# A change to a kernel

A Trainium2 kernel in Tile. Each change is traced through the code before it is run; then its result is given, and at the end why.

## The inputs

From the reference program:

~~~python
D_MODEL = 1024
BATCH = 1
SEQ = 2048
DEPTH = 1
CHUNK = 64
N_LEFT_CHUNKS = 8
HEAD_DIM = 64
D_ATT = 3 * D_MODEL // 8
D_RET = 3 * D_MODEL // 8
D_CONV = D_MODEL - D_ATT - D_RET
D_MIX = D_ATT + D_CONV + D_RET
H_ATT = D_ATT // HEAD_DIM
H_RET = D_RET // HEAD_DIM
CONV_K = 31
REL_CLIP = 128
D_FF = 4 * D_MODEL
D_PLE = 256
ROPE_THETA = 10000.0
EPS = 1e-6
SPLIT_SIZES = [D_ATT, D_ATT, D_ATT, 2 * D_CONV, D_RET, D_RET, D_RET, D_RET]
D_IN = sum(SPLIT_SIZES)
kernel_name = "hymba_style_chunk_causal_hybrid_trunk"
_first_inputs = setup_inputs
_narrow_inputs = setup_inputs
~~~

The reference program's inputs, by name, type and shape:

~~~text
x: float32 [1, 2048, 1024]
p: float32 [1, 1, 2048, 256]
norm_mix_g: float32 [1, 1024]
w_in: float32 [1, 1024, 3200]
qn_g: float32 [1, 64]
kn_g: float32 [1, 64]
rel_bias: float32 [1, 6, 257]
conv_w: float32 [1, 31, 256]
conv_b: float32 [1, 256]
conv_ln_g: float32 [1, 256]
conv_ln_b: float32 [1, 256]
conv_pw_w: float32 [1, 256, 256]
conv_pw_b: float32 [1, 256]
ret_gn_g: float32 [1, 384]
w_o: float32 [1, 1024, 1024]
norm_ffn_g: float32 [1, 1024]
w1: float32 [1, 1024, 4096]
w2: float32 [1, 4096, 1024]
norm_ple_g: float32 [1, 1024]
w_pg: float32 [1, 1024, 1024]
w_ple: float32 [1, 256, 1024]
~~~

## The kernel

This version passes the check below.

~~~python
import math
from contextlib import ExitStack
import numpy as np
import concourse.bass as bass
import concourse.tile as tile
from concourse import mybir
from concourse.masks import make_identity
from concourse._compat import with_exitstack
F32 = mybir.dt.float32
F32R = mybir.dt.float32r
AF = mybir.ActivationFunctionType
ALU = mybir.AluOpType
AX = mybir.AxisListType
P = 128
D = 1024
S = 2048
T = 512
NB = S // T
NT = T // P
KT = D // P
HD = 64
NH = 6
NPAIR = NH // 2
NTAP = 31
DC = 256
DFF = 4096
EPS = 1e-6
UNIT = 1024
HALF = 512
AHEAD = 2500
LATE = -1000
SQ = -150
AT, RT = (2, 4, 6), (3, 5, 7)
WOA = [(j, k) for ks in ((0, 1, 2, 3), (4, 5)) for j in range(2) for k in ks] + [(j, k) for j in range(2, KT) for k in range(6)]
@with_exitstack
def trunk(ctx, tc, a, out):
    nc = tc.nc
    V, A, G = nc.vector, nc.scalar, nc.gpsimd
    clk, posn = [0.0], [0.0]
    class PE:
        @staticmethod
        def matmul(o, x, y, start, stop):
            n = y.shape[-1]
            if y.dtype == F32R:
                clk[0] += max(n, 240) / 2200.0 * x.shape[0] / P
            else:
                clk[0] += max(4 * n * x.shape[-1] / P, 240) / 2200.0
            tc.keep_in_program_order(nc.tensor.matmul(o, x, y, start=start, stop=stop))
        @staticmethod
        def transpose(o, x, i):
            clk[0] += 240 / 2200.0
            tc.keep_in_program_order(nc.tensor.transpose(o, x, i))
    gp = ctx.enter_context(tc.tile_pool(name="gp", bufs=1))
    cpool = ctx.enter_context(tc.tile_pool(name="const", bufs=1))
    sp = ctx.enter_context(tc.tile_pool(name="sp", bufs=1))
    dram = ctx.enter_context(tc.tile_pool(name="dram", bufs=1, space=bass.MemoryType.DRAM))
    kept, seen = {}, {}
    ps = ctx.enter_context(tc.tile_pool(name="ps", bufs=1, space=bass.MemoryType.PSUM))
    def ctile(name, shape, src=None, dt=F32):
        t = cpool.tile(shape, dt, tag=name, name=name)
        if src is not None:
            nc.sync.dma_start(t, src)
        return t
    def stile(tag, bufs, shape, name=None, dt=F32):
        return sp.tile(list(shape), dt, tag=tag, name=name or tag, bufs=bufs)
    def rawt(name):
        return stile("raw", 2, [P, UNIT], name)
    def big(name, slot):
        return gp.tile([P, 8, T], F32R, tag=f"big{slot}", name=name, bufs=1)
    def anat(name):
        return stile("anat", 5, [P, 256], name)
    def rnat(name):
        return stile("rnat", 4, [P, 512], name)
    def etmp(name):
        return stile("et", 4, [P, 256], name)
    def tmp(name, n):
        return stile("t", 4, [P, n], name)
    def kv(name, shape=(P, 512), dt=F32):
        return stile("kv", 17, shape, name, dt)
    def cv(name, dt=F32, n=T):
        return stile("cv", 5, [P, n], name, dt)
    cnt = [0]
    def accb():
        return ps.tile([P, 512], F32, tag="acc", name="acc", bufs=2)
    def sb2(name):
        return ps.tile([P, 1024], F32, tag="s", name=name, bufs=2)
    def wide():
        cnt[0] += 1
        return accb() if cnt[0] % 4 < 2 else sb2("w")[:, :512]
    def rbank(name):
        return ps.tile([P, 512], F32, tag="r", name=name, bufs=1)
    def pob(name):
        return ps.tile([P, T], F32, tag="po", name=name, bufs=1)
    def f(t):
        return t.bitcast(F32)
    def wtile():
        return gp.tile([P, 2, 2, HALF], F32R, tag="w", name="w", bufs=6)
    def wsplit(w, x, n, eng):
        A.activation(w[:, 0, :n], x, AF.Copy)
        eng.tensor_tensor(w[:, 1, :n], x, f(w[:, 0, :n]), ALU.subtract)
    def wstage(key, u, n=HALF):
        d = kept[key] = dram.tile([P, 2, 2, n], F32, tag="k_" + key, name="k_" + key)
        nc.sync.dma_start(d, f(u)[:, :, :, :n])
    def wunit(name, i, n=HALF):
        key = name + "_".join(map(str, i))
        seen[key] = seen.get(key, 0) + 1
        with tc.high_priority(offset=AHEAD):
            u = wtile()
            if key in kept:
                nc.sync.dma_start(f(u)[:, :, :, :n], kept[key])
            else:
                raw = rawt("raw")
                nc.sync.dma_start(raw[:, : 2 * n], a[name][i])
                for c in range(2):
                    wsplit(u[:, c], raw[:, c * n : c * n + n], n, V)
        if key not in kept and seen[key] == (2 if name == "w2" else 1):
            wstage(key, u, n)
        return [u[:, 0], u[:, 1]]
    def wnat(name, p, n=HALF):
        ws = [w for i in range(4) for w in wunit(name, (p, i), n)]
        return lambda k: (ws[k][:, 0, :n], ws[k][:, 1, :n])
    def wstat(name, i):
        return blocks(wunit(name, (i,)))
    def blocks(ws):
        return lambda k: tuple(ws[k // 4][:, i, (k % 4) * P : (k % 4) * P + P] for i in range(2))
    def cost(n):
        return 3 * n / 2400.0
    def stream(name, *i):
        got = {}
        def blk(n):
            if n // 8 not in got:
                got.clear()
                got[n // 8] = wunit(name, (*i, n // 8))
            return tuple(got[n // 8][n % 8 // 4][:, s, (n % 4) * P : (n % 4) * P + P] for s in range(2))
        return blk
    def mm3s(o, x, y, start, stop):
        c = cost(o.shape[-1]) / 3
        PE.matmul(o, x[0], y[0], start=start, stop=False)
        yield c
        PE.matmul(o, x[0], y[1], start=False, stop=False)
        yield c
        PE.matmul(o, x[1], y[0], start=False, stop=stop)
    def gemm(items, nk, lag, lhs, rhs, n, evac):
        items = list(items)
        banks = {}
        for step in range((len(items) - 1) * lag + nk):
            for i, it in enumerate(items):
                k = step - i * lag
                if 0 <= k < nk:
                    if k == 0:
                        banks[i] = accb()
                    yield from mm3s(banks[i][:, :n], lhs(it, k), rhs(it, k), k == 0, k == nk - 1)
                    if k == nk - 1:
                        evac(it, banks.pop(i))
                    yield cost(n) / 3
    def tok(xh, xl, k0=0):
        return lambda t, k: (xh[:, k0 + k, t * P : t * P + P], xl[:, k0 + k, t * P : t * P + P])
    def rstd(o, var, n):
        G.tensor_tensor(o, var, nhalf[:, :n], ALU.pow)
    def split_tr(b, hi, lo, scale):
        A.activation(hi, b, AF.Copy, scale=scale)
        V.scalar_tensor_tensor(lo, b, scale, f(hi), ALU.mult, ALU.subtract)
    def stat_steps(w, nk, hi, lo, o, n):
        for k in range(nk):
            yield from mm3s(o, w(k), (hi(k), lo(k)), k == 0, k == nk - 1)
            yield cost(n) / 3
    def low_last(w, nk, hi, lo, o, n):
        c = cost(n) / 3
        for k in range(nk):
            for i in range(2):
                PE.matmul(o, w(k)[i], hi(k), start=(k + i == 0), stop=False)
                yield c
        for k in range(nk):
            PE.matmul(o, w(k)[0], lo(k), start=False, stop=(k == nk - 1))
            yield c
    def sumsq(halves, junk, ss, t):
        for j in range(2):
            A.activation(junk[j], halves[j], AF.Square, scale=1.0 / 32.0, accum_out=ss[:, 2 * t + j : 2 * t + j + 1])
    def meansq(ss, c=0, n=NT):
        v = ss[:, : 2 * NT].rearrange("p (t j) -> p t j", j=2)[:, c : c + n]
        o = ss[:, 2 * NT + c : 2 * NT + c + n]
        V.scalar_tensor_tensor(o, v[:, :, 1], EPS, v[:, :, 0], ALU.add, ALU.add)
        return o
    def rms_split(j, gidx, x, sq):
        h = cur["h"][j]
        g = ng[:, gidx, j : j + 1]
        A.activation(x[0][:, j], h, AF.Copy, scale=g)
        V.scalar_tensor_tensor(x[1][:, j], h, g, f(x[0][:, j]), ALU.mult, ALU.subtract)
        with tc.high_priority(offset=SQ):
            if j == 0:
                A.activation(sq, h, AF.Square)
            else:
                q = tmp("q", T)
                A.activation(q, h, AF.Square)
                V.tensor_tensor(sq, sq, q, ALU.add)
    def rms_rstd(r):
        b = rbank("ms")
        sq = cur["sq"]
        for t in range(NT):
            PE.matmul(b[:, t : t + 1], sq[:, t * P : t * P + P], ones, start=True, stop=True)
        v = stile("rms", 2, [P, 2 * NT])
        V.tensor_scalar(v[:, :NT], b[:, :NT], 1.0 / D, EPS, ALU.mult, ALU.add)
        rstd(v[:, NT:], v[:, :NT], NT)
        yield
        bcast(v[:, NT:], r)
        yield
    def bcast(v, r):
        b = rbank("rb")
        for t in range(NT):
            PE.transpose(b[:, t * P : t * P + P], v[:, t : t + 1].to_broadcast([P, P]), ident)
        A.activation(r, b[:, :T], AF.Copy)
    cur = {}
    W = dict(qk=5.0, st=4.5, ts=2.0, vo=1.6, r0=3.5, r1=2.4, r2=1.8, r3=11, c1=5.0, c2=4.0, c3=0.6)
    def xnorm(blk):
        xh, xl = big("xh", 0), big("xl", 1)
        cur["x"] = xh, xl
        tk = slice(blk * T, blk * T + T)
        ss = stile("xss", 1, [P, 44])
        def stats(t):
            x = [rnat("xs") for _ in range(2)]
            with tc.high_priority(offset=AHEAD):
                for j in range(2):
                    nc.sync.dma_start(x[j], a["x"][blk * T + t * P : blk * T + t * P + P, j * 512 : j * 512 + 512])
            sumsq(x, x, ss, t)
        for k in range(KT):
            raw = rnat("xraw") if blk else kv("xraw")
            with tc.high_priority(offset=AHEAD):
                nc.sync.dma_start(raw, a["xT"][k][:, tk])
            split_tr(raw, xh[:, k], xl[:, k], ng[:, 0, k : k + 1])
            if blk == 0:
                with tc.high_priority(offset=LATE):
                    q = tmp("q", T) if k else kv("sq0")
                    A.activation(q, raw, AF.Square)
                    if k:
                        V.tensor_tensor(sq, sq, q, ALU.add)
                    else:
                        sq = q
            yield
        r = ss[:, 12:16]
        if blk:
            for t in range(NT):
                stats(t)
                yield
            rstd(r, meansq(ss), NT)
        else:
            b = rbank("ms")
            for t in range(NT):
                PE.matmul(b[:, t : t + 1], sq[:, t * P : t * P + P], ones, start=True, stop=True)
            V.tensor_scalar(ss[:, 8:12], b[:, :NT], 1.0 / D, EPS, ALU.mult, ALU.add)
            rstd(r, ss[:, 8:12], NT)
        rk = ss[:, 16:40].rearrange("p (t n) -> p t n", n=NH)
        V.tensor_tensor(rk, kdec.unsqueeze(1).to_broadcast([P, NT, NH]),
                        r.unsqueeze(2).to_broadcast([P, NT, NH]), ALU.mult)
        rh = ss[:, 40:44]
        V.tensor_scalar(rh, r, 0.5, None, ALU.mult)
        cur["r"], cur["rk"], cur["rh"] = r, rk, rh
        yield
    def conv_proj(blk):
        xh, xl = cur["x"]
        hi, lo = (lambda k: xh[:, k]), (lambda k: xl[:, k])
        gls = []
        def sigmoid(b):
            sig = tmp("sig", T)
            V.tensor_tensor(sig, b, cur["R"], ALU.mult)
            A.activation(sig, sig, AF.Tanh, scale=0.5)
            V.scalar_tensor_tensor(sig, sig, 1.0, cur["R"], ALU.add, ALU.mult)
            return sig
        def glu(c, b, sig):
            gl = cv("gl", n=T + NTAP - 1)
            V.tensor_copy(gl[:, : NTAP - 1], hist[:, c])
            V.scalar_tensor_tensor(gl[:, NTAP - 1 :], b, 0.5, sig, ALU.mult, ALU.mult)
            V.tensor_copy(hist[:, c], gl[:, T:])
            gls.append(gl)
        if blk == 0:
            ss = [sb2("cvp") for _ in range(2)]
            bs = [s[:, i * 512 : i * 512 + 512] for s in ss for i in range(2)]
            for k in range(KT):
                u = cur["w"][k // 2][:, k % 2]
                for i in range(4):
                    w = tuple(u[:, x, i * P : i * P + P] for x in range(2))
                    yield from mm3s(bs[i], w, (hi(k), lo(k)), k == 0, k == KT - 1)
                    yield cost(T) / 3
        else:
            for c in range(2):
                if c == 0:
                    cur["R"] = cv("R")
                    bcast(cur["r"], cur["R"])
                b = accb()
                yield from stat_steps(wstat("wc", 2 * c), KT, hi, lo, b, T)
                sig = sigmoid(b)
                b = accb()
                yield from stat_steps(wstat("wc", 2 * c + 1), KT, hi, lo, b, T)
                glu(c, b, sig)
        def rest():
            if blk == 0:
                cur["R"] = cv("R")
                bcast(cur["r"], cur["R"])
                yield
                for c in range(2):
                    glu(c, bs[2 * c + 1], sigmoid(bs[2 * c]))
            ys = []
            with tc.high_priority(offset=LATE):
                for c in range(2):
                    gl = gls[c]
                    y = cv("y")
                    V.tensor_scalar(y, gl[:, :T], cw[:, c, 0:1], cvec[:, 0, c : c + 1], ALU.mult, ALU.add)
                    for j in range(1, NTAP):
                        V.scalar_tensor_tensor(y, gl[:, j : j + T], cw[:, c, j : j + 1], y, ALU.mult, ALU.add)
                    ys.append(y)
            cur["ys"] = ys
            yield
        if blk:
            for _ in rest():
                pass
        else:
            cur["rest"] = rest
    def load_pw():
        cur["pw"] = pww = ctile("pww", [P, 2, 2 * DC], dt=F32R)
        raw = tmp("pwraw", 512)
        nc.sync.dma_start(raw, a["pw"])
        A.activation(pww[:, 0], raw, AF.Copy)
        V.tensor_tensor(pww[:, 1], raw, f(pww[:, 0]), ALU.subtract)
        yield
    def consts():
        for t, n in ((gng, "ret_gn_g"), (geps, "geps"), (gstate, "gstate")):
            nc.sync.dma_start(t, a[n])
        yield
    def conv_mix():
        ys, pww = cur["ys"], cur["pw"]
        mh, ml = mix()
        z = [cv("z") for _ in range(2)]
        for u in range(2):
            b = rbank("cvt")
            b2 = b.rearrange("p (t n) -> p t n", n=DC)
            s6 = stile("s6", 2, [P, 20])
            for i in range(2):
                t = 2 * u + i
                for c in range(2):
                    PE.transpose(b2[:, i, c * P : c * P + P], ys[c][:, t * P : t * P + P], ident)
            for i in range(2):
                V.bn_stats(s6[:, 6 * i : 6 * i + 6], b2[:, i])
                V.bn_aggr(s6[:, 12 + 2 * i : 14 + 2 * i], s6[:, 6 * i : 6 * i + 6])
            mv = s6[:, 12:16].rearrange("p (t c) -> p t c", c=2)
            V.tensor_scalar(s6[:, 16:18], mv[:, :, 1], EPS, None, ALU.add)
            rstd(s6[:, 18:20], s6[:, 16:18], 2)
            for i in range(2):
                V.tensor_scalar(z[u][:, i * DC : i * DC + DC], b2[:, i], s6[:, 12 + 2 * i : 13 + 2 * i],
                                s6[:, 18 + i : 19 + i], ALU.subtract, ALU.mult)
            yield W["c1"], 5.0
        hl = []
        for c in range(2):
            b = rbank("cvb")
            for t in range(NT):
                PE.transpose(b[:, t * P : t * P + P], z[t // 2][:, (t % 2) * DC + c * P : (t % 2) * DC + c * P + P], ident)
            u = tmp("u", T)
            A.activation(ys[c], b, AF.Tanh, bias=cvh[:, 1, c : c + 1], scale=cvh[:, 0, c : c + 1])
            A.activation(u, b, AF.Identity, bias=cvh[:, 1, c : c + 1], scale=cvh[:, 0, c : c + 1])
            V.scalar_tensor_tensor(ys[c], ys[c], 1.0, u, ALU.add, ALU.mult)
            yh, yl = cv("yh", F32R), cv("yl", F32R)
            A.activation(yh, ys[c], AF.Copy)
            V.tensor_tensor(yl, ys[c], f(yh), ALU.subtract)
            hl.append((yh, yl))
            yield W["c2"], 3.0
        yield W["c3"]
        for c in range(2):
            b = rbank("cpw")
            w = lambda k: tuple(pww[:, i, k * DC + c * P : k * DC + c * P + P] for i in range(2))
            for k in range(2):
                for _ in mm3s(b, w(k), hl[k], k == 0, k == 1):
                    pass
            bias = cvec[:, 3, c : c + 1]
            A.activation(mh[:, c], b, AF.Identity, bias=bias)
            V.scalar_tensor_tensor(ml[:, c], b, bias, f(mh[:, c]), ALU.add, ALU.subtract)
            yield W["c2"]
    def att_proj(p):
        xh, xl = cur["x"]
        r = cur["r"]
        nats = [None] * NT
        v = kv("v", (P, NT, P))
        cur["an", p], cur["v", p] = nats, v
        def evac(t, b):
            n = anat("an")
            raw, sq = etmp("qk"), etmp("sq")
            rt = r[:, t : t + 1]
            A.activation(raw, b[:, :256], AF.Copy, scale=rt)
            A.activation(v[:, t], b[:, 256:384], AF.Copy, scale=rt)
            A.activation(sq, raw, AF.Square)
            ss = stile("ass", 4, [P, 12])
            V.tensor_reduce(ss[:, 0:4], sq.rearrange("p (g d) -> p g d", d=HD), AX.X, ALU.add)
            V.tensor_scalar(ss[:, 4:8], ss[:, 0:4], 1.0 / HD, EPS, ALU.mult, ALU.add)
            rstd(ss[:, 8:12], ss[:, 4:8], 4)
            V.tensor_tensor(n.rearrange("p (g d) -> p g d", d=HD), raw.rearrange("p (g d) -> p g d", d=HD),
                            ss[:, 8:12].unsqueeze(2).to_broadcast([P, 4, HD]), ALU.mult)
            nats[t] = n
        rhs = wnat("wa", p, 384)
        yield from gemm(range(NT), KT, 5, tok(xh, xl), lambda t, k: rhs(k), 384, evac)
    def mix():
        if "m" not in cur:
            cur["m"] = big("mh", 2), big("ml", 3)
        return cur["m"]
    def att_mix(p):
        nats, v = cur["an", p], cur["v", p]
        kprev, vprev = kvc[p]
        hs = slice(0, HD), slice(HD, P)
        q = [kv("q", dt=F32R) for _ in range(2)]
        k = [kv("k", dt=F32R) for _ in range(2)]
        b = sb2("qkT")
        for j in range(2):
            for t in range(NT):
                PE.transpose(b[:, j * T + t * P : j * T + t * P + P], nats[t][:, j * P : j * P + P], ident)
        for j, (x, gain) in enumerate(((q, qg), (k, kg))):
            split_tr(b[:, j * T : j * T + T], x[0], x[1], gain[:, 0:1])
        yield W["qk"]
        rs = stile("rs", 2, [P, 16])
        bias = []
        for h in range(2):
            bt = stile("bias", 2, [P, 640])
            with tc.high_priority(offset=200):
                nc.sync.dma_start(bt, a["bias"][2 * p + h])
            bias.append(bt)
        po = pob("po")
        def scores(t):
            x = slice(t * P, t * P + P)
            ss = [sb2("sc") for _ in range(2)]
            c0 = t * P if kprev is not None else 512
            c1 = 512 + (t + 1) * P
            segs = [(k, 0, 512, c1 - 512)]
            if kprev is not None:
                segs.append((kprev, c0, c0, 512 - c0))
            for kk, ko, so, n in segs:
                for i, (a_, b_) in enumerate(((0, 0), (0, 1), (1, 0))):
                    for h in range(2):
                        PE.matmul(ss[h][:, so : so + n], q[a_][hs[h], x], kk[b_][hs[h], ko : ko + n],
                                  start=(i == 0), stop=(i == 2))
            n = c1 - c0
            out = []
            for h, s in enumerate(ss):
                pt = tmp("pt", 640)
                nm = stile("nm", 3, [P, 1])
                V.tensor_tensor_reduce(pt[:, :n], s[:, c0:c1], bias[h][:, 640 - n :], -1.0, 3e38,
                                       ALU.add, ALU.min, nm[:, 0:1])
                A.activation(pt[:, :n], pt[:, :n], AF.Exp, bias=nm[:, 0:1], scale=-1.0,
                             accum_out=rs[:, 2 * t + h : 2 * t + h + 1])
                out.append((s, pt, c0 // P, n // P))
            return out
        def trans(t, h, s, pt, g0, nch):
            n = nch * P
            for c in range(nch):
                PE.transpose(s[:, c * P : c * P + P], pt[:, c * P : c * P + P], ident)
            pT = tmp("pT", 640)
            if h == 0:
                A.activation(pT[:, :n], s[:, :n], AF.Copy)
            else:
                V.tensor_copy(pT[:, :n], s[:, :n])
            return pT
        def values(t, pT, g0, nch):
            for c in range(nch):
                g = g0 + c
                vv = vprev[:, g] if g < 4 else v[:, g - 4]
                for h in range(2):
                    hr = slice(h * HD, h * HD + HD)
                    PE.matmul(po[hr, t * P : t * P + P], vv[:, hr], pT[h][:, c * P : c * P + P],
                              start=(c == 0), stop=(c == nch - 1))
        sc = []
        def both(t):
            sc[:] = scores(t)
            return clk[0] + W["st"]
        rdy = both(0)
        pT = span = None
        for t in range(NT):
            yield rdy - clk[0]
            if t:
                values(t - 1, pT, *span)
            pT = [trans(t, h, *sc[h]) for h in range(2)]
            span = sc[0][2:]
            yield W["ts"]
            if t < NT - 1:
                rdy = both(t + 1)
        V.reciprocal(rs[:, 8:16], rs[:, 0:8])
        rb = tmp("rb", T).rearrange("p (t n) -> p t n", n=P)
        V.tensor_copy(rb.rearrange("p t (h d) -> p (t h) d", d=HD),
                      rs[:, 8:16].unsqueeze(2).to_broadcast([P, 8, HD]))
        yield W["vo"]
        b = sb2("rT")
        for i in range(NT):
            PE.transpose(b[:, i * P : i * P + P], rb[:, i], ident)
        rT = tmp("rT", T)
        A.activation(rT, b[:, :T], AF.Copy)
        values(NT - 1, pT, *span)
        yield 0
        kvc[p] = k, v
        mh, ml = mix()
        V.tensor_tensor(rT, po, rT, ALU.mult)
        A.activation(mh[:, AT[p]], rT, AF.Copy)
        V.tensor_tensor(ml[:, AT[p]], rT, f(mh[:, AT[p]]), ALU.subtract)
        yield 0
    def ret_proj(blk, p):
        xh, xl = cur["x"]
        r, rk = cur["r"], cur["rk"]
        if p == 0:
            cs = cur["cs"] = stile("cs", 1, [P, NT, 96])
            with tc.high_priority(offset=200):
                nc.sync.dma_start(cs, a["rope"][blk])
        cs = cur["cs"]
        nats = [None] * NT
        cur["rn", p] = nats
        def evac(t, b):
            n = rnat("rn")
            raw, rb = etmp("rqk"), etmp("rb")
            rt = r[:, t : t + 1]
            A.activation(raw, b[:, :256], AF.Copy, scale=rt)
            for h in range(2):
                x = slice(256 + h * HD, 256 + h * HD + HD)
                A.activation(n[:, x], b[:, x], AF.Copy, scale=rk[:, t, 2 * p + h : 2 * p + h + 1])
            A.activation(n[:, 384:], b[:, 384:], AF.Copy, scale=cur["rh"][:, t : t + 1])
            bc = lambda x, m: x.unsqueeze(1).to_broadcast([P, m, 32])
            r4 = raw.rearrange("p (g s d) -> p g s d", s=2, d=32)
            b4 = rb.rearrange("p (g s d) -> p g s d", s=2, d=32)
            V.tensor_tensor(b4[:, :, 0], r4[:, :, 1], bc(cs[:, t, 32:64], 4), ALU.mult)
            V.tensor_tensor(b4[:, :, 1], r4[:, :, 0], bc(cs[:, t, 64:], 4), ALU.mult)
            V.tensor_tensor(n[:, :256].rearrange("p (g d) -> p g d", d=32), raw.rearrange("p (g d) -> p g d", d=32),
                            bc(cs[:, t, :32], 8), ALU.mult)
            V.tensor_tensor(n[:, :256], n[:, :256], rb, ALU.add)
            e = etmp("e")[:, :P]
            A.activation(e, n[:, 384:], AF.Tanh)
            V.scalar_tensor_tensor(n[:, 384:], e, 1.0, n[:, 384:], ALU.add, ALU.mult)
            nats[t] = n
        rhs = wnat("wr", p)
        yield from gemm(range(NT), KT, 5, tok(xh, xl), lambda t, k: rhs(k), 512, evac)
    def ret_mix(p):
        ns = cur["rn", p]
        hrs = slice(0, HD), slice(HD, P)
        now, nxt = st[p]
        rm = stile("rm", 1, [P, 2, P])
        nc.sync.dma_start(rm, a["rmask"][:, 2 * p : 2 * p + 2])
        st[p].reverse()
        b = rbank("rkv")
        for t in range(NT):
            for h, hr in enumerate(hrs):
                PE.matmul(b[hr, t * P + h * HD : t * P + h * HD + HD], ns[t][:, P + h * HD : P + h * HD + HD],
                          ns[t][:, 256 + h * HD : 256 + h * HD + HD], start=True, stop=True)
        states = [now] + stm + [nxt]
        for t in range(NT):
            for hr in hrs:
                V.scalar_tensor_tensor(states[t + 1][hr, hr], states[t][hr, hr], gstate[hr, p : p + 1],
                                       b[hr, t * P + hr.start : t * P + hr.stop], ALU.mult, ALU.add)
        yield W["r0"], 3.5
        b = rbank("rqT")
        for t in range(NT):
            PE.transpose(b[:, t * P : t * P + P], ns[t][:, :P], ident)
        qT = stile("rq", 1, [P, T])
        for h, hr in enumerate(hrs):
            V.tensor_copy(qz[hr, :, h], b[hr].rearrange("p (t n) -> p t n", n=P))
        A.activation(qT, b, AF.Copy)
        yield W["r1"], 2.4
        b = rbank("rkT")
        for t in range(NT):
            PE.transpose(b[:, t * P : t * P + P], ns[t][:, P : 2 * P], ident)
        kT = stile("ro", 1, [P, T], "rk")
        A.activation(kT, b, AF.Copy)
        yield W["r1"], 2.4
        at = stile("rat", 1, [P, NT, 2 * P])
        mask = rm.rearrange("p h n -> p (h n)").unsqueeze(1).to_broadcast([P, 2, 2 * P])
        for u in range(2):
            b = rbank("rsc")
            for i in range(2):
                t = 2 * u + i
                PE.matmul(b[:, i * 256 : i * 256 + 256], kT[:, t * P : t * P + P],
                          qz[:, t].rearrange("p h n -> p (h n)"), start=True, stop=True)
            V.tensor_tensor(at[:, 2 * u : 2 * u + 2], b.rearrange("p (t n) -> p t n", n=256), mask, ALU.mult)
            yield W["r2"]
        b = rbank("rout")
        for t in range(NT):
            PE.matmul(b[:, t * P : t * P + P], qT[:, t * P : t * P + P], states[t], start=True, stop=False)
            for h in range(2):
                PE.matmul(b[:, t * P + h * HD : t * P + h * HD + HD], at[:, t, h * P : h * P + P],
                          ns[t][:, 256 + h * HD : 256 + h * HD + HD], start=False, stop=(h == 1))
        o = stile("ro", 1, [P, T])
        A.activation(o, b, AF.Copy)
        g6 = stile("g6", 1, [P, 80])
        mv = g6[:, 48:64].rearrange("p (g c) -> p g c", c=2)
        for g in range(8):
            V.bn_stats(g6[:, 6 * g : 6 * g + 6], o[:, g * HD : g * HD + HD])
            V.bn_aggr(g6[:, 48 + 2 * g : 50 + 2 * g], g6[:, 6 * g : 6 * g + 6])
        V.tensor_tensor(g6[:, 64:72].rearrange("p (t h) -> p t h", h=2), mv[:, :, 1].rearrange("p (t h) -> p t h", h=2),
                        geps[:, 2 * p : 2 * p + 2].unsqueeze(1).to_broadcast([P, NT, 2]), ALU.add)
        rstd(g6[:, 72:80], g6[:, 64:72], 8)
        o3 = o.rearrange("p (g d) -> p g d", d=HD)
        V.tensor_tensor(o3, o3, mv[:, :, 0].unsqueeze(2).to_broadcast([P, 8, HD]), ALU.subtract)
        V.tensor_tensor(o3, o3, g6[:, 72:80].unsqueeze(2).to_broadcast([P, 8, HD]), ALU.mult)
        for t in range(NT):
            x = slice(t * P, t * P + P)
            V.tensor_tensor(o[:, x], o[:, x], ns[t][:, 384:], ALU.mult)
        yield W["r3"]
        mh, ml = mix()
        b = rbank("roT")
        for t in range(NT):
            PE.transpose(b[:, t * P : t * P + P], o[:, t * P : t * P + P], ident)
        split_tr(b, mh[:, RT[p]], ml[:, RT[p]], gng[:, p : p + 1])
        yield 0
    def wo_a(blk):
        mh, ml = mix()
        tk = slice(blk * T, blk * T + T)
        h = cur["h"] = [kv("h") for _ in range(KT)]
        with tc.high_priority(offset=AHEAD):
            for j in range(KT):
                nc.sync.dma_start(h[j], a["xT"][j][:, tk])
        w = stream("w_oa")
        banks = {}
        for i, (j, k) in enumerate(WOA):
            if k == 0:
                banks[j] = accb()
            yield from mm3s(banks[j], w(i), (mh[:, k], ml[:, k]), k == 0, k == 5)
            if k == 5:
                with tc.high_priority(offset=60):
                    V.tensor_tensor(h[j], h[j], banks.pop(j), ALU.add)
            yield cost(T) / 3
    def wo_b():
        mh, ml = mix()
        h = cur["h"]
        x = cur["x2"] = big("xh", 0), big("xl", 1)
        sq = cur["sq"] = rnat("sq")
        cur["r2"] = None
        w = stream("w_ob")
        for j in range(KT):
            b = wide()
            for k in range(2):
                yield from mm3s(b, w(2 * j + k), (mh[:, 6 + k], ml[:, 6 + k]), k == 0, k == 1)
                if k == 1:
                    with tc.high_priority(offset=60):
                        V.tensor_tensor(h[j], h[j], b, ALU.add)
                    rms_split(j, 1, x, sq)
                yield cost(T) / 3
        del cur["m"]
    def norm2():
        r = cv("r2")
        for _ in rms_rstd(r):
            yield
        cur["r2"] = r
    def ffn1(g):
        hid = cur["hid", g] = big("hid", 2 + g % 2)
        xh, xl = cur["x2"]
        held = []
        def evac(j, b):
            r = tmp("r", T)
            s = tmp("s", T)
            V.scalar_tensor_tensor(r, b, 0.0, cur["r2"], ALU.max, ALU.mult)
            A.activation(hid[:, j], r, AF.Square)
            A.activation(s, r, AF.Square)
            V.tensor_tensor(hid[:, 4 + j], s, f(hid[:, j]), ALU.subtract)
        for j in range(4):
            b = wide()
            steps = (low_last if g == j == 0 else stat_steps)(wstat("w1", 4 * g + j), KT, lambda k: xh[:, k], lambda k: xl[:, k], b, T)
            for c in steps:
                while held and cur["r2"] is not None:
                    evac(*held.pop(0))
                yield c
            held.append((j, b))
        while held:
            evac(*held.pop(0))
    def ffn2(g, last):
        h, hid = cur["h"], cur["hid", g]
        if last:
            x = cur["x3"] = big("xh", 0), big("xl", 1)
            sq = cur["sq"] = cv("sq")
        w = stream("w2", g)
        for j in range(KT):
            b = wide()
            for k in range(4):
                yield from mm3s(b, w(4 * j + k), (hid[:, k], hid[:, 4 + k]), k == 0, k == 3)
                if k == 3:
                    V.tensor_tensor(h[j], h[j], b, ALU.add)
                    if last:
                        rms_split(j, 2, x, sq)
                yield cost(T) / 3
    def late():
        x = cur["x3"] = big("xh", 2), big("xl", 3)
        sq = cur["sq"] = rnat("sq")
        for j in range(KT):
            rms_split(j, 2, x, sq)
            yield
    def late_rstd():
        cur["r3"] = stile("ro", 1, [P, T], "r3")
        yield from rms_rstd(cur["r3"])
    def ple_load(blk):
        pt = cur["pt"] = []
        with tc.high_priority(offset=AHEAD):
            for k in range(2):
                raw = tmp("praw", T)
                nc.sync.dma_start(raw, a["pT"][k][:, blk * T : blk * T + T])
                ph, pl = f(rnat("ph")).bitcast(F32R), f(rnat("pl")).bitcast(F32R)
                A.activation(ph, raw, AF.Copy)
                V.tensor_tensor(pl, raw, f(ph), ALU.subtract)
                pt.append((ph, pl))
        yield
    def gate(blk, half):
        xh, xl = cur["x3"]
        h = cur["h"]
        tk = slice(blk * T, blk * T + T)
        pt = cur["pt"]
        w = stream("w_g", half)
        held = []
        for i in range(4):
            j = 4 * half + i
            end = blk == NB - 1 and j == KT - 1
            ws = [w(10 * i + k) for k in range(10)]
            for x in (slice(0, T // 2), slice(T // 2, T)) if end else (slice(0, T),):
                n = x.stop - x.start
                gt = tmp("gate", T)[:, :n]
                o = None
                for k in (*range(2), *range(2, 10)) if j == 0 else (*range(2, 10), *range(2)):
                    if k == 0:
                        o = e = sb2("ple")[:, :n]
                    elif k == 2:
                        o = b = accb()[:, :n]
                    y = pt[k] if k < 2 else (xh[:, k - 2], xl[:, k - 2])
                    yield from mm3s(o, ws[k], (y[0][:, x], y[1][:, x]), k in (0, 2), k in (1, 9))
                    if k == 9:
                        V.tensor_tensor(gt, b, cur["r3"][:, x], ALU.mult)
                        A.activation(gt, gt, AF.Tanh, scale=0.5)
                    if k == (9 if j == 0 else 1):
                        V.scalar_tensor_tensor(gt, gt, 1.0, e, ALU.add, ALU.mult)
                        V.scalar_tensor_tensor(h[j][:, x], gt, 0.5, h[j][:, x], ALU.mult, ALU.add)
                        held.append((out[j * P : j * P + P, blk * T + x.start : blk * T + x.stop], h[j][:, x]))
                    if held and (end or k == 6):
                        nc.sync.dma_start(*held.pop())
                    yield cost(n) / 3
        while held:
            nc.sync.dma_start(*held.pop())
    kvc = [(None, None)] * NPAIR
    ng_ = DFF // 512
    segs, start = [], {}
    total = [0.0]
    def seg(name, gen, c):
        start[name] = (total[0], c)
        segs.append(gen)
        total[0] += c
    cP, cA = 32 * cost(512), 32 * cost(384)
    for b in range(NB):
        seg(("conv", b), lambda b=b: conv_proj(b), cP)
        if b:
            for half in range(2):
                seg(("gate", b - 1, half), lambda b=b, half=half: gate(b - 1, half), cP + 8 * cost(512))
        for p in range(NPAIR):
            seg(("ap", b, p), lambda p=p: att_proj(p), cA)
            seg(("rp", b, p), lambda b=b, p=p: ret_proj(b, p), cP)
        seg(("woa", b), lambda b=b: wo_a(b), 48 * cost(512))
        seg(("wob", b), wo_b, 16 * cost(512))
        seg(("g1", b, 0), lambda: ffn1(0), cP)
        for g in range(ng_):
            if g + 1 < ng_:
                seg(("g1", b, g + 1), lambda g=g: ffn1(g + 1), cP)
            seg(("g2", b, g), lambda b=b, g=g: ffn2(g, g == ng_ - 1 and b == NB - 1), cP)
    for half in range(2):
        seg(("gate", NB - 1, half), lambda half=half: gate(NB - 1, half), cP + 8 * cost(512))
    tasks = []
    AS, RS, RT0, CS, CE, RE, LE, LF, NE, NF, GE, GF, AS0, CS0, CE0 = 0.4, 0.35, 0.09, 0.4, 0.5, 0.95, 0.4, 0.7, 0.4, 0.55, 0.16, 0.22, 0.4, 0.5, 0.5
    def at(name, frac):
        s, c = start[name]
        return s + frac * c
    def spread(n, t0, t1):
        return [t0 + (t1 - t0) * i / (n - 1) for i in range(n)]
    def place(gen, ts):
        tasks.append([ts, gen, None])
    chains = [[], [], []]
    rfree = [0.0]
    slow = [1.0]
    def chain(i, gen, start, end):
        chains[i].append([start, end, gen, None, 0.0])
    L = NB - 1
    place(load_pw, [at(("ap", 0, 0), 0.5)])
    place(lambda: first, [at(("conv", 0), 0.9)])
    place(lambda: cur["rest"](), [at(("ap", 0, 0), 0.03), at(("ap", 0, 0), 0.07)])
    place(consts, [at(("rp", 0, 0), 0.3)])
    for b in range(NB):
        if b:
            place(lambda b=b: xnorm(b), spread(13, at(("g2", b - 1, 6), 0.05), at(("g2", b - 1, 7), 0.95)))
            place(late, spread(8, at(("conv", b), 0.01), at(("conv", b), LE)))
            place(lambda b=b: ple_load(b - 1), [at(("conv", b), 0.3)])
            place(late_rstd, [at(("conv", b), LF), at(("conv", b), LF + 0.28)])
        if b:
            chain(2, conv_mix, at(("ap", b, 1), 0.6), at(("rp", b, 2), 0.9))
        else:
            chain(2, conv_mix, at(("ap", b, 2), 0.1), at(("rp", b, 2), 0.9))
        for p in range(NPAIR):
            nxt = ("rp", b, p + 1) if p < 2 else ("wob", b)
            chain(0, lambda p=p: att_mix(p), at(("rp", b, p), AS if b or p else AS0), at(nxt, AS if p < 2 else 0.0))
            chain(1, lambda p=p: ret_mix(p), at(("ap", b, p + 1), RS) if p < 2 else at(("woa", b), RT0),
                  at(nxt, RE if p < 2 else 0.0))
        place(norm2, [at(("g1", b, 0), NE), at(("g1", b, 0), NF)])
    place(lambda: ple_load(L), [at(("g2", L, 7), 0.0)])
    place(late_rstd, [at(("gate", L, 0), GE), at(("gate", L, 0), GF)])
    def advance(pos):
        posn[0] = pos
        slow[0] = 1.2 if pos < at(("woa", 0), 0.0) else 1.0
        for t in list(tasks):
            while t[0] and t[0][0] <= pos:
                t[0].pop(0)
                if t[2] is None:
                    t[2] = t[1]()
                next(t[2], None)
            if not t[0]:
                for _ in t[2]:
                    pass
                tasks.remove(t)
        for c in chains:
            while c and c[0][0] <= pos:
                t = c[0]
                if t[1] > pos and clk[0] < (t[4] if c is chains[0] else max(t[4], rfree[0])):
                    break
                if t[3] is None:
                    t[3] = t[2]()
                try:
                    d = next(t[3])
                    d, r = d if isinstance(d, tuple) else (d, 2.0)
                    t[4] = clk[0] + d * slow[0] + 0.01
                    if c is not chains[0]:
                        rfree[0] = clk[0] + r * slow[0]
                except StopIteration:
                    c.pop(0)
    with tc.high_priority(offset=AHEAD):
        nhalf = ctile("nhalf", [P, 8])
        G.memset(nhalf, -0.5)
        ng = ctile("ng", [P, 3, KT])
        ident = ctile("ident", [P, P])
        make_identity(nc, ident)
        ones = ctile("ones", [P, 1])
        A.activation(ones, nhalf[:, 0:1], AF.Copy, scale=-2.0)
        kdec = ctile("kdec", [P, NH], a["kdec"])
    first = xnorm(0)
    with tc.high_priority(offset=4 * AHEAD):
        nc.sync.dma_start(ng, a["norm_g"])
    cur["w"] = []
    for k in range(KT):
        c = k % 2
        if c == 0:
            raw, u = rawt("raw"), wtile()
            cur["w"].append(u)
        x = raw[:, c * HALF : c * HALF + HALF]
        with tc.high_priority(offset=2 * AHEAD):
            if k == 0:
                nc.sync.dma_start(x, a["wk"][k])
            next(first)
            if k:
                nc.sync.dma_start(x, a["wk"][k])
            wsplit(u[:, c], x, HALF, V)
    qg = ctile("qg", [P, 1], a["qn_g"])
    V.tensor_scalar(qg, qg, HD ** -0.5, None, ALU.mult)
    kg = ctile("kg", [P, 1], a["kn_g"])
    cw = ctile("cw", [P, 2, NTAP], a["conv_w"])
    cvec = ctile("cvec", [P, 4, 2], a["cvec"])
    cvh = ctile("cvh", [P, 2, 2])
    V.tensor_scalar(cvh, cvec[:, 1:3], 0.5, None, ALU.mult)
    gng = ctile("gng", [P, NPAIR])
    geps = ctile("geps", [P, NH])
    gstate = ctile("gstate", [P, NPAIR])
    hist = ctile("hist", [P, 2, NTAP - 1])
    G.memset(hist, 0.0)
    qz = ctile("qz", [P, NT, 2, P])
    G.memset(qz, 0.0)
    st = []
    for p in range(NPAIR):
        st.append([ctile(f"st{p}{i}", [P, P]) for i in range(2)])
        for x in st[p]:
            G.memset(x, 0.0)
    stm = [ctile(f"stm{i}", [P, P]) for i in range(NT - 1)]
    for x in stm:
        G.memset(x, 0.0)
    pos = 0.0
    for gen in segs:
        for c in gen():
            pos += c
            advance(pos)
    advance(1e9)
def _consts():
    pos = np.arange(S, dtype=np.float32)
    inv = np.float32(10000.0) ** (-np.arange(0, HD, 2, dtype=np.float32) / np.float32(HD))
    ang = pos[:, None] * inv[None, :]
    cs = np.concatenate([np.cos(ang), -np.sin(ang), np.sin(ang)], axis=1).astype(np.float32)
    rope = cs.reshape(NB, NT, P, 96).transpose(0, 2, 1, 3)
    g = 1.0 - 2.0 ** (-5.0 - np.arange(NH, dtype=np.float64))
    lg = np.log(g)
    n = np.arange(P)
    k_, q_ = n[:, None], n[None, :]
    same = (k_ // 64) == (q_ // 64)
    dist = np.where(same, np.abs(q_ - k_), q_ - k_)
    keep = same | (q_ > k_)
    ex = dist - (q_ + 1) - (127 - k_)
    mask = np.where(keep[:, None, :], np.exp(lg[None, :, None] * ex[:, None, :]), 0.0)
    qd = np.exp(lg[None, :] * (n[:, None] + 1)) / 8.0
    kd = np.exp(lg[None, :] * (127 - n[:, None]))
    gst = np.repeat(np.exp(lg * P).reshape(NPAIR, 2).T, HD, axis=0)
    c = lambda x: np.ascontiguousarray(x, dtype=np.float32)
    return dict(rope=c(rope), rmask=c(mask), kdec=c(kd), geps=c(EPS / (qd * qd)), gstate=c(gst))
def _layout(i):
    c = np.ascontiguousarray
    o = {}
    o["x"] = i["x"][0]
    o["pT"] = c(i["p"][0, 0].T).reshape(2, P, S)
    o["xT"] = c(i["x"][0].T).reshape(KT, P, S)
    o["norm_g"] = c(np.stack([i["norm_mix_g"][0], i["norm_ffn_g"][0], i["norm_ple_g"][0]]).reshape(3, KT, P).transpose(2, 0, 1))
    win = i["w_in"][0]
    def units(cols, nu):
        n = cols.shape[1]
        nk = cols.shape[0] // (nu * P)
        return cols.reshape(nu, nk, P, n).transpose(0, 2, 1, 3).reshape(nu, P, nk * n)
    def pair(offs, p):
        return np.concatenate([win[:, f + p * P : f + p * P + P] for f in offs], axis=1)
    o["wa"] = c(np.stack([units(pair((0, 384, 768), p), 4) for p in range(NPAIR)]))
    o["wr"] = c(np.stack([units(pair((1664, 2048, 2432, 2816), p), 4) for p in range(NPAIR)]))
    o["wc"] = c(np.concatenate([units(win[:, f : f + P], 1) for f in (1408, 1152, 1536, 1280)]))
    o["wk"] = c(np.stack([win[:, f : f + P] for f in (1408, 1152, 1536, 1280)], axis=1).reshape(KT, P, 4 * P))
    o["pw"] = c(units(i["conv_pw_w"][0], 1)[0])
    wo = i["w_o"][0].reshape(8, P, D)[[3, 4, 0, 5, 1, 6, 2, 7]].reshape(D, D)
    def blocks(w, order):
        b = [w[k * P : k * P + P, j * P : j * P + P] for j, k in order]
        return np.concatenate(b, axis=1).reshape(P, -1, 8 * P).transpose(1, 0, 2)
    o["w_oa"] = c(blocks(wo, WOA))
    o["w_ob"] = c(blocks(wo, [(j, k) for j in range(KT) for k in (6, 7)]))
    w1 = i["w1"][0]
    o["w1"] = c(np.concatenate([units(w1[:, f : f + P], 1) for f in range(0, DFF, P)]))
    w2 = i["w2"][0]
    o["w2"] = c(np.stack([blocks(w2, [(j, 4 * g + k) for j in range(KT) for k in range(4)]) for g in range(8)]))
    wg = np.concatenate([i["w_ple"][0], i["w_pg"][0]], axis=0)
    o["w_g"] = c(np.stack([blocks(wg, [(4 * f + j, k) for j in range(4) for k in range(10)]) for f in range(2)]))
    q = np.arange(P)[:, None]
    j = np.arange(640)[None, :]
    rel = np.clip(512 + q - j, -128, 128) + 128
    dead = ((q < 64) & (j >= 576)) | ((q >= 64) & (j < 64))
    o["bias"] = c(np.where(dead[None], np.float32(-1e30), i["rel_bias"][0][:, rel]))
    o["qn_g"] = c(np.tile(i["qn_g"][0], 2)[:, None])
    o["kn_g"] = c(np.tile(i["kn_g"][0], 2)[:, None])
    o["conv_w"] = c(i["conv_w"][0].T.reshape(2, P, NTAP).transpose(1, 0, 2))
    o["cvec"] = c(np.stack([i[k][0].reshape(2, P) for k in ("conv_b", "conv_ln_g", "conv_ln_b", "conv_pw_b")]).transpose(2, 0, 1))
    o["ret_gn_g"] = c(i["ret_gn_g"][0].reshape(NPAIR, P).T)
    o.update(_consts())
    return o
def kernel(**inputs):
    import concourse.bacc as _bacc
    from concourse.bass_utils import run_bass_kernel_spmd as _run
    nc = _bacc.Bacc("TRN2", target_bir_lowering=False, num_devices=1, dynamic_dma_scratch_size=1024)
    arrays, aps = {}, {}
    for name, arr in _layout({k: np.asarray(v) for k, v in inputs.items()}).items():
        arr = np.ascontiguousarray(arr)
        arrays[f"in_{name}_dram"] = arr
        aps[name] = nc.dram_tensor(f"in_{name}_dram", arr.shape, mybir.dt.from_np(arr.dtype), kind="ExternalInput").ap()
    o = nc.dram_tensor("out_0_dram", (D, S), F32, kind="ExternalOutput").ap()
    with tile.TileContext(nc) as tc:
        trunk(tc, aps, o)
    r = _run(nc, [arrays], core_ids=[0])
    return np.ascontiguousarray(r.results[0]["out_0_dram"].T).reshape(1, S, D)
~~~

## The check

Each version is built for the chip and then run in the instruction-level simulator with its race detector on. The run must end, and the outputs must be finite and agree with the reference within bounds. A version can fail by a data race, a semaphore race, a deadlock, NaN or inf, wrong values, a read of memory that it has not written, or a refusal by the build. The simulator fills memory that was never written with NaN and refuses most reads of bytes that still belong to an earlier tile. Tile gives a tile its slot at its first write; tiles of one tag take their slots in the order in which the code first writes them, while other ready work may be reordered; a deadlock over slots is found when the kernel is built.

## Change 1, to the kernel above

~~~diff
--- before.py
+++ after.py
@@ -224,7 +224,7 @@
             sumsq(x, x, ss, t)
         for k in range(KT):
             raw = rnat("xraw") if blk else kv("xraw")
-            with tc.high_priority(offset=AHEAD):
+            with tc.high_priority(offset=AHEAD if blk else 2 * AHEAD):
                 nc.sync.dma_start(raw, a["xT"][k][:, tk])
             split_tr(raw, xh[:, k], xl[:, k], ng[:, 0, k : k + 1])
             if blk == 0:
@@ -828,7 +828,7 @@
         A.activation(ones, nhalf[:, 0:1], AF.Copy, scale=-2.0)
         kdec = ctile("kdec", [P, NH], a["kdec"])
     first = xnorm(0)
-    with tc.high_priority(offset=4 * AHEAD):
+    with tc.high_priority(offset=3 * AHEAD // 2):
         nc.sync.dma_start(ng, a["norm_g"])
     cur["w"] = []
     for k in range(KT):
@@ -837,12 +837,11 @@
             raw, u = rawt("raw"), wtile()
             cur["w"].append(u)
         x = raw[:, c * HALF : c * HALF + HALF]
+        with tc.high_priority(offset=AHEAD):
+            next(first)
         with tc.high_priority(offset=2 * AHEAD):
-            if k == 0:
-                nc.sync.dma_start(x, a["wk"][k])
-            next(first)
-            if k:
-                nc.sync.dma_start(x, a["wk"][k])
+            nc.sync.dma_start(x, a["wk"][k])
+        with tc.high_priority(offset=AHEAD):
             wsplit(u[:, c], x, HALF, V)
     qg = ctile("qg", [P, 1], a["qn_g"])
     V.tensor_scalar(qg, qg, HD ** -0.5, None, ALU.mult)
~~~

### Trace

1. The diff, hunk by hunk.
- Hunk 1, `xnorm`: the priority offset of the `xraw` load from `a["xT"][k][:, tk]` becomes 2 * AHEAD = 5000 for block 0 and stays 2500 for later blocks. Tag `kv` (17 slots) for block 0.
- Hunk 2: the load of `ng` drops from offset 10000 to 3 * 2500 // 2 = 3750. Tag `ng`, one slot.
- Hunk 3: `next(first)` now runs before the `wk` load for every k, under offset 2500. The `wk` load stays at 5000 and `wsplit` drops to 2500. Tags `raw` (2 slots), `w` (6), `kv`, `t` (4), `big0`, `big1`.

2. Legality of operands. No shape, dtype or engine changes. `3 * AHEAD // 2` is the integer 3750. `with tc.high_priority(offset=AHEAD if blk else 2 * AHEAD)` parses as a conditional on the argument. No tile is added, so space is unchanged.

3. Generator and context interplay. `next(first)` runs inside a `with`; the `with` blocks inside `xnorm` open and close between yields. For block 0 the yield sits after `if blk == 0:`, outside the LATE block. The nesting is therefore balanced, and the first trip still creates `xh`, `xl`, `ss` and the load for k=0.

4. Does `ng` have its data before its first read? `nc.sync.dma_start(ng, a["norm_g"])` is traced after `first = xnorm(0)`, but that call only makes the generator. The body starts at the first `next`, after the load of `ng` in code order. The read `ng[:, 0, k : k + 1]` in `split_tr` is traced later, so the tracked read-after-write dependency holds at any priority.

5. First-write order of tags. Tag `raw`: tiles at k=0,2,4,6, two slots, first written by the DMA of c=0. The order before was load, `next` at k=0 only; tags `kv` and `raw` are different, so the swap does not reorder any one tag. Tag `w`: four tiles, six slots, first written by `wsplit`.

6. Can the `raw` slots lock? At k=4 the third `raw` tile needs the first to be released, which needs `wsplit` for k=0 and k=1. Those need two loads already issued and two `w` slots, both free. A load without a slot waits and the ready splits proceed. `wsplit` does not depend on anything behind the waiting load except possibly queue order on SP.

7. What sits behind a waiting `wk` load on SP? The `xraw` loads for later k are on SP too. `wsplit` on ScalarE and VectorE needs only earlier loads. The `xraw` tiles use `kv`: eight `xraw` plus one `sq0` make 9 of 17, so none waits. A cycle would need `wsplit` k=0 to wait for something blocked by load k=4. ScalarE order: `split_tr` k=0 needs `xraw` 0 and `ng`. Suppose `ng` at 3750 is ordered behind a load at 5000 that waits for slots. If SP is blocked on `wk` k=4 and `ng` is behind it, then `split_tr` k=0 waits for `ng`. Would `wsplit` k=0 sit behind `split_tr` k=0 on ScalarE?

8. Test of that cycle. Per the stage description, the scheduler allocates slots from a free pool or emits wait conditions while ordering by priority heap. If `wk` k=4 is placed on SP, its wait is on the release of `raw` 0, whose accessors must already have been scheduled for the slot to be known. `wsplit` k=0 and k=1 would then already stand in the ScalarE and VectorE order. If `split_tr` k=0 stands before them, `ng` must have been scheduled before it, hence before `wk` k=4 on SP. A consistent topological order thus rules out the cycle: every instruction waits only for ones scheduled earlier.

9. Tag `t` and LATE. In block 0, q tiles for k=1..7 take `t`, four slots, first written at a LATE-relative priority. `tmp("q", T)` is written and read only by the square and the add into `sq`. `sq` at k=0 is `kv("sq0")`. These depend on `xraw` loads and on each other. The nested offset shifts from 5000 - 1000 to 2500 - 1000, if offsets add; later `t` users (`pwraw`, `sig`) come after in code order. The q chain needs no `t` tile of a later user.

10. Tag `kv` order: `xraw` 0, `sq0`, `xraw` 1, ... `xraw` 7. `sq0` is first written by a Square with LATE priority, while `xraw` 1 has a 5000 load. First writes of one tag follow code order, so `xraw` 1 may wait for that Square. Does the Square wait on `xraw` 1? It reads only `xraw` 0. The order closes; only latency may grow. The same order existed before.

11. Values. `wsplit` writes `w[:, 0]`, then the remainder, with unchanged reads; `conv_proj` reads `cur["w"][k // 2][:, k % 2]`, appended in the same order. The `next` count stays eight, and the ninth is placed through `lambda: first`. `keep_in_program_order` on TensorE is untouched, since the eight steps issue no matmul. Two DMAs on SP are unordered by issue, but each consumer waits on its own full completion.

12. Forecast: the riskiest new access is the read of `ng` by `split_tr` with its load demoted below the `xraw` and `wk` loads. It closes on the load being traced before `next(first)`, with the slot argument of step 8 covering `raw`. No fault was found; a pass is forecast.

Verdict before the run: it passes the check (chance of passing: 91 in 100).

### Result

The version passed the check.

## Why change 1 passed

A near version read memory that it had not written, or went out of bounds:

~~~text
RuntimeError: Attempt to read data for sbuf tensor ng_71 (id: 7) accessed memory that's uninitialized
~~~

From that version to this one:

~~~diff
--- before.py
+++ after.py
@@ -225,5 +225,5 @@
         for k in range(KT):
             raw = rnat("xraw") if blk else kv("xraw")
-            with tc.high_priority(offset=AHEAD):
+            with tc.high_priority(offset=AHEAD if blk else 2 * AHEAD):
                 nc.sync.dma_start(raw, a["xT"][k][:, tk])
             split_tr(raw, xh[:, k], xl[:, k], ng[:, 0, k : k + 1])
@@ -829,4 +829,6 @@
         kdec = ctile("kdec", [P, NH], a["kdec"])
     first = xnorm(0)
+    with tc.high_priority(offset=3 * AHEAD // 2):
+        nc.sync.dma_start(ng, a["norm_g"])
     cur["w"] = []
     for k in range(KT):
@@ -836,10 +838,8 @@
             cur["w"].append(u)
         x = raw[:, c * HALF : c * HALF + HALF]
-        with tc.high_priority(offset=AHEAD if k else 2 * AHEAD):
+        with tc.high_priority(offset=AHEAD):
             next(first)
-        with tc.high_priority(offset=2 * AHEAD if k else 3 * AHEAD):
+        with tc.high_priority(offset=2 * AHEAD):
             nc.sync.dma_start(x, a["wk"][k])
-            if k == 0:
-                nc.sync.dma_start(ng, a["norm_g"])
         with tc.high_priority(offset=AHEAD):
             wsplit(u[:, c], x, HALF, V)
~~~

The riskiest point is the `ng` load. `split_tr(raw, xh[:, k], xl[:, k], ng[:, 0, k : k + 1])` takes it as the ScalarE scale and the VectorE scalar on the first `next(first)`. Tile records a read-after-write dependency only for a write traced before the read. Here `nc.sync.dma_start(ng, a["norm_g"])` stands after `first = xnorm(0)`, which only creates the generator, and before the loop whose `next(first)` runs the body. The write is therefore traced first, and the readers wait for it whatever offset 3750 does to its place among the loads.

In the near version that load stood under `if k == 0:` after `next(first)`. The k = 0 `split_tr` was traced with no earlier writer of `ng`, so nothing made it wait for the load. The message names `ng_71` as uninitialized, which matches. It does not name the reading instruction; likely it is the k = 0 `A.activation` in `split_tr`. The rule rests on the code's trace order, Tile's access-history tracking and the message. Priority may reorder only ready work, so lowering `ng` from 10000 to 3750 costs at most time.

On a chip. No chip run of this version is shown, and a pass in the simulator leaves that open.

The trace in hindsight. Step 4 decided it: the generator body starts at the first `next`, after the `ng` load in code order. One step has a false count. Step 6: "two `w` slots" is wrong, since `raw, u = rawt("raw"), wtile()` runs only at c = 0, so `wsplit` for k=0 and k=1 fills the two halves of one `w` tile and needs one slot; its conclusion stands. Steps 8 and 9 lean on guesses about the scheduler's order and adding offsets; the pass settles that the build found no slot cycle.

To carry over. When a change moves a constant's load or the first `next` of a generator that reads it, check that the load is still traced before that `next`; a priority offset cannot replace this order.
